# A change to a kernel

A Trainium2 kernel in raw Bass. Each change is traced through the code before it is run; then its result is given, and at the end why.

## The inputs

From the reference program:

~~~python
D_MODEL = 1024
BATCH = 1
SEQ = 256
DEPTH = 2
CTX_LEN = 256
GRID_W = 64
N_MOD = 9
D_FF = 2816
EPS = 1e-6
A_HEADS = 4
A_HEAD_DIM = 128
A_WIDTH = A_HEADS * A_HEAD_DIM
MLSTM_CHUNK = 128
CONV_W = 3
B_GROUPS = 4
B_GROUP_DIM = 128
B_WIDTH = B_GROUPS * B_GROUP_DIM
SGU_CHUNK = 128
EVEN_IN = 4 * A_WIDTH + 4 * A_HEADS + 2 * B_WIDTH
EVEN_MIX = A_WIDTH + B_WIDTH
C_HEADS = 16
C_KV_HEADS = 4
C_GROUP = C_HEADS // C_KV_HEADS
C_HEAD_DIM = 64
WINDOW = 128
ATTN_BLOCK = 128
ODD_QKV = (C_HEADS + 2 * C_KV_HEADS) * C_HEAD_DIM
ROPE_BASE = 10000.0
N_EVEN = (DEPTH + 1) // 2
N_ODD = DEPTH // 2
f32 = jnp.float32
DEPTH_2 = 1
N_ATTN_HEADS = 16
QK_NOPE_DIM = 64
QK_ROPE_DIM = 32
V_HEAD_DIM = 64
Q_LORA_RANK = 384
KV_LORA_RANK = 256
ROPE_THETA = 10000.0
Q_BLOCK = 128
ATTN_SCALE = (QK_NOPE_DIM + QK_ROPE_DIM) ** -0.5
N_SSD_HEADS = 16
SSD_HEAD_DIM = 64
SSD_GROUPS = 2
HEADS_PER_GROUP = N_SSD_HEADS // SSD_GROUPS
SSD_STATE = 128
SSD_CONV = 5
SSD_CHUNK = 128
FFN_CONV = 3
def setup_inputs(seed=0):
    out = dict(first_inputs(seed))
    for name, value in second_inputs(seed + 1).items():
        if name != "x":
            out[name + "_2"] = value
    return out
def setup_inputs(seed=0):
    import zlib
    import numpy as np
    out = dict(_drawn_inputs(seed))
    spreads = {}
    factors = {'mlstm_norm': 8.0,
     'sgu_norm': 6.77,
     'sgu_b': 3.428,
     'attn_sink': 25.867,
     'q_norm_2': 8.0,
     'ssd_conv_b_2': 5.676,
     'ssd_d_2': 7.098,
     'ffn_conv_b_2': 8.0}
    for name, (base, spread) in spreads.items():
        noise = np.random.default_rng([zlib.crc32(name.encode()), seed]).standard_normal(out[name].shape)
        drawn = base * np.exp(spread * noise) if base else spread * noise
        out[name] = __import__('jax').numpy.asarray(drawn.astype(out[name].dtype))
    for name, factor in factors.items():
        out[name] = (out[name] * factor).astype(out[name].dtype)
    return out
~~~

## The kernel

This version passes the check below. Parts that the changes do not touch are left out, as marked.

~~~python
from contextlib import ExitStack
from itertools import count
import numpy as np
import concourse.bass as bass
from concourse import mybir
ALU = mybir.AluOpType
ACT = mybir.ActivationFunctionType
AX = mybir.AxisListType
F32 = mybir.dt.float32
F32R = mybir.dt.float32r
P = 128
D = 1024
KD = D // P
SEQ = 256
TOK = 2 * SEQ
TT = TOK // P
X_TILES = SEQ // P
EPS = 1e-6
F = 2816
# ... lines 20 to 22 left out
HEADS = 4
HEAD = 128
# ... lines 25 to 29 left out
C_DIM = 64
ROPE_BASE = 10000.0
GRID_W = 64
M_HEADS = 16
NOPE = 64
ROPE = 32
QD = NOPE + ROPE
V_DIM = 64
Q_RANK = 384
KV_RANK = 256
HEADS_AT_ONCE = 4
S_HEADS = 16
S_DIM = 64
# ... lines 43 to 48 left out
CHUNK = 2048
# ... lines 50 to 63 left out
def shape_constants():
# ... lines 65 to 69 left out
    turn = np.zeros((P, P), np.float32)
# ... lines 71 to 81 left out
    row = (np.arange(SEQ) // GRID_W).astype(np.float32)
    col = (np.arange(SEQ) % GRID_W).astype(np.float32)
# ... lines 84 to 91 left out
    axis = ROPE // 2
# ... lines 93 to 103 left out
class Line:
    def __init__(self, semaphore):
        self.semaphore, self.count, self.steps, self.passed = semaphore, 0, [], {}
    def wait(self, *marks):
        for m in marks:
# ... lines 109 to 113 left out
            if self.passed.get(id(m.semaphore), 0) < m.value:
                self.passed[id(m.semaphore)] = m.value
                self.steps.append((None, m.semaphore, m.value))
    def do(self, emit, *after, counted=True):
        self.wait(*after)
        if counted:
            self.count += 1
            self.steps.append((emit, self.semaphore, 1))
        else:
            self.steps.append((emit, None, 0))
        return Mark(self.semaphore, self.count)
    def load(self, out, in_, semaphore, value, *after):
        self.wait(*after)
        self.steps.append((lambda e: e.dma_start(out, in_), semaphore, 16))
        return Mark(semaphore, value)
    def last(self):
# ... lines 130 to 140 left out
        self.free = [(b, ()) for b in buffers]
    def take(self):
        return self.free.pop(0)
    def give(self, buffer, *last_use):
        self.free.append((buffer, last_use))
class Chunk:
    pass
class Program:
    def __init__(self, nc, dram, mem, sems, order):
        self.nc, self.dram, self.mem, self.sems = nc, dram, mem, sems
        self.PE, self.ACT, self.DVE, self.SP, self.POOL = (Line(sems[n]) for n in ("pe", "act", "dve", "sp", "pool"))
        self.banks = Buffers(mem["banks"])
        self.temps = Buffers(mem["temps"])
        self.columns = Buffers(mem["columns"])
# ... lines 155 to 157 left out
        self.chunks = {}
# ... lines 159 to 165 left out
    def tt(self, out, a, b, op, *after, line=None):
        return (line or self.DVE).do(lambda e: e.tensor_tensor(out, a, b, op), *after)
# ... lines 168 to 176 left out
    def act(self, out, in_, func, *after, **kw):
        return self.ACT.do(lambda e: e.activation(out, in_, func, **kw), *after)
    def mm(self, out, lhs, rhs, start, stop, *after, counted=False):
        return self.PE.do(lambda e: e.matmul(out, lhs, rhs, start=start, stop=stop, skip_group_check=True),
                          *after, counted=counted)
    def turn(self, out, in_, *after, counted=False):
        ident = self.mat("ident")[0:in_.shape[0], 0:in_.shape[0]]
        return self.PE.do(lambda e: e.transpose(out, in_, ident), *after, counted=counted)
# ... lines 185 to 188 left out
        return self.mm(out, wl, xh, False, stop, counted=counted)
# ... lines 190 to 192 left out
    def vec(self, name, i=0, n=1):
        at = VECTORS[name][0] + i
        return self.mem["vectors"][:, at:at + n]
    def mat(self, name):
        at = MATRICES.index(name) * P
# ... lines 198 to 220 left out
        name, at, width, parts = self.order[i]
# ... lines 222 to 230 left out
        c.ready = self.split(c.hi, c.lo, c.raw, c.landed, self.split_free[s])
        self.raw_free[slot] = c.ready
    def next_chunk(self, name, at, width, parts=True):
# ... lines 234 to 265 left out
        per = D // 256
        self.side += [(name, k, sec, q, pair, dest, bias, sections) for sec in sections for q in range(per)]
    def side_step(self, n=1):
        for _ in range(n):
            if not self.side:
                return
            name, k, sec, q, pair, dest, bias, _ = self.side.pop(0)
# ... lines 273 to 286 left out
    def end_side(self):
        if self.side_open is None:
            return
        row, ready, dest, bias, at = self.side_open
        self.side_open = None
        bank, free = self.banks.take()
# ... lines 293 to 306 left out
    def add_squares(self, bank, i, count, squares, *after):
        rows = slice(32 * (i % 4), 32 * (i % 4) + 32)
        return self.mm(bank[rows, 0:squares.shape[1]], self.mat("ones")[:, 0:32], squares, i < 4,
                       i + 4 >= count, *after, counted=True)
    def rstd(self, bank, count, n, width, *after):
        rows = 32 * min(count, 4)
        sums, free = self.temps.take()
        m = self.act(sums[0:rows, 0:n], bank[0:rows, 0:n], ACT.Copy, *after, free)
        self.banks.give(bank, m)
        total, free = self.banks.take()
        tiles = n // P
        for tt in range(tiles):
# ... lines 319 to 321 left out
        col, free = self.columns.take()
# ... lines 323 to 326 left out
        wide, free = self.banks.take()
# ... lines 328 to 330 left out
    def spread(self, bank, columns, tiles, *after):
        for tt in range(tiles):
            m = self.mm(bank[:, tt * P:(tt + 1) * P], columns[:, tt:tt + 1].broadcast_to((P, P)),
                        self.mat("ident"), True, True, *after, counted=tt == tiles - 1)
        return m
    def norm_of(self, tiles, n, width, *after):
        bank, free = self.banks.take()
# ... lines 338 to 350 left out
        sq, free = self.temps.take()
# ... lines 352 to 370 left out
        ready, scaled = [], []
# ... lines 372 to 391 left out
    def project(self, name, at, ktiles, cols, n, sources, ready, finish, first=True, last=True,
                banks=None, tokens=False, col0=0):
        chunk = self.next_chunk(name, at, ktiles * cols)
        hi = chunk.hi.rearrange("p (k n) -> p k n", k=ktiles)
        lo = chunk.lo.rearrange("p (k n) -> p k n", k=ktiles)
        out = []
        for t in range(cols // P):
            bank, free = self.banks.take() if banks is None else banks[t]
            for k in range(ktiles):
                c = slice(t * P, (t + 1) * P)
                xh, xl = sources(k)
                m = self.mm3(bank[:, 0:n], (hi[:, k, c], lo[:, k, c]), (xh, xl), first and k == 0,
                             last and k == ktiles - 1, chunk.ready, free, ready[k] if ready else None,
                             counted=k == ktiles - 1)
            out.append((bank, m))
        self.done_with(chunk, m)
        if last:
            for t, (bank, m) in enumerate(out):
                finish(t, bank, m)
        return out
    def project_group(self, specs, n, sources, ready):
        opened = []
        for name, at, cols, finish in specs:
# ... lines 415 to 427 left out
        for _, _, banks, finish in opened:
            for t, (bank, m) in enumerate(banks):
                finish(t, bank, m)
    def project_tokens(self, name, at, ktiles, cols, tiles, sources, ready, finish, view=None):
        chunk = self.next_chunk(name, at, ktiles * cols) if view is None else view
        hi = chunk.hi.rearrange("p (k n) -> p k n", k=ktiles)
        lo = chunk.lo.rearrange("p (k n) -> p k n", k=ktiles)
        for pair in range(len(tiles) // 2):
            bank, free = self.banks.take()
            for j in range(2):
                tt = tiles[2 * pair + j]
                for k in range(ktiles):
                    xh, xl = sources(k, tt)
                    m = self.mm3(bank[:, j * cols:(j + 1) * cols], (xh, xl), (hi[:, k, :], lo[:, k, :]), k == 0,
                                 k == ktiles - 1, chunk.ready, free, ready[k] if ready else None,
                                 counted=k == ktiles - 1)
            if pair == len(tiles) // 2 - 1:
                self.done_with(chunk, m)
            finish(pair, bank, m)
    def n_parts(self, k, n=TOK):
        return self.mem["n_hi"][:, k, 0:n], self.mem["n_lo"][:, k, 0:n]
    def add_gated(self, bank, m, k, gate, n, final=True):
# ... lines 450 to 458 left out
        ready = self.norm(self.mod_scale(dest, secs[1]), self.mod_scale(dest, secs[0]), n)
# ... lines 460 to 462 left out
        t, free = self.temps.take()
# ... lines 464 to 468 left out
    def hidden(self, w_in, w_out, n, ready, gate, finish):
# ... lines 470 to 484 left out
        def outward(half):
# ... lines 486 to 498 left out
            for j in tiles:
                self.a_free[placed[j][0]] = self.PE.last()
# ... lines 501 to 503 left out
        self.project_group([(w_in[0], w_in[1] + j, 2 * P, lambda t, bank, m, j=j: found[j].__setitem__(t, (bank, m)))
# ... lines 505 to 513 left out
    def even_mixer(self, dest):
        mem = self.mem
        n = TOK
        self.barrier()
        ready = self.norm(self.mod_scale(dest, 4), self.mod_scale(dest, 3), n)
# ... lines 519 to 522 left out
        src = lambda k: self.n_parts(k)
        src_t = lambda k, tt: (mem["n_hi"][:, k, tt * P:(tt + 1) * P], mem["n_lo"][:, k, tt * P:(tt + 1) * P])
        def conv(base, out):
            def finish(t, bank, m):
# ... lines 527 to 530 left out
                w = lambda tap: self.vec("conv", tap * 8 + tile)
                m = self.act(x[:, :], bank[:, :], ACT.Copy, m, free, scale=w(1))
                m = self.stt(xv[:, :, 1:SEQ], bv[:, :, 0:SEQ - 1], w(0), xv[:, :, 1:SEQ], ALU.mult, ALU.add, m)
                m = self.stt(xv[:, :, 0:SEQ - 1], bv[:, :, 1:SEQ], w(2), xv[:, :, 0:SEQ - 1], ALU.mult, ALU.add, m)
                self.banks.give(bank, m)
                m = self.act(out[:, tile % 4, :], x[:, :], ACT.Silu, m)
                self.temps.give(x, m)
            return finish
        small = mem["small"]
        gates = small[:, 0:TT * 16].rearrange("p (t g) -> p t g", t=TT)
        gate_marks, u_marks, vb_marks = [], [], []
        def store_u(t, bank, m):
# ... lines 543 to 553 stand in the diff
                             bank[:, :].rearrange("p (t n) -> p t n", t=2), ACT.Gelu_apprx_tanh, m)
                self.banks.give(bank, m)
                vb_marks.append(m)
# ... lines 557 to 563 stand in the diff
            self.project("even_in", c, KD, 256, n, src, ready, conv(2 * c, q_t))
        gv = gates.rearrange("p t (d w h) -> p t d w h", d=2, w=2)
        lf, e1, c_col, tmp = (small[:, i:i + 8 * TT].rearrange("p (t d h) -> p t d h", t=TT, d=2)
                              for i in (96, 128, 160, 192))
        m = self.log_one_plus_exp(lf, e1, gv[:, :, :, 1, :], -1.0, gate_marks, tmp)
        m_lf = self.ts(lf, lf, -1.0, None, ALU.mult, None, m)
        ss = small[:, 64:64 + TT]
        for tt in range(TT):
# ... lines 572 to 574 left out
        m = self.act(ss, ss, ACT.Sqrt, m, scale=1.0 / W_B, bias=mem["eps"][:, 0:1])
        m = self.DVE.do(lambda e: e.reciprocal(ss, ss), m)
        for tt in range(TT):
            m_vb = self.ts(vb[:, tt, :], vb[:, tt, :], ss[:, tt:tt + 1], None, ALU.mult, None, m)
        for c in range(2, 4):
            self.project("even_in", c, KD, 256, n, src, ready, conv(2 * c, k_t))
        bank, free = self.banks.take()
        bv = bank[:, 0:8 * TT].rearrange("p (t d h) -> p t d h", t=TT, d=2)
        for tt in range(TT):
            for d in range(2):
                tri = self.mat(("tri_f", "tri_b")[d])
                m = self.mm(bv[:, tt, d, :], tri, lf[:, tt, d, :], True, True, m_lf, free,
# ... lines 587 to 590 left out
        for g in range(GROUPS_B):
            bank, free = self.banks.take()
            for tt in range(TT):
                m = self.mm(bank[:, tt * P:(tt + 1) * P], vb[:, tt, g * P:(g + 1) * P], ws_t[:, g, :], True, True,
                            m_vb, tables, free, counted=tt == TT - 1)
            t, free = self.temps.take()
            m = self.stt(t[:, :].rearrange("p (t c) -> p t c", t=TT), bank[:, :].rearrange("p (t c) -> p t c", t=TT),
                         self.vec("sgu", g), sb[:, g, :].unsqueeze(1).broadcast_to((P, TT, P)), ALU.mult, ALU.add,
# ... lines 599 to 602 left out
            b_marks.append(m)
        for c in range(2):
            def store_v(pair, bank, m, c=c):
                m = self.act(v[:, 2 * pair:2 * pair + 2, c * 256:(c + 1) * 256],
                             bank[:, :].rearrange("p (t n) -> p t n", t=2), ACT.Copy, m)
# ... lines 608 to 613 left out
        n_used = self.PE.last()
# ... lines 615 to 618 left out
        ready = self.head_norms(mem["e_vb"], o_t)
        for c in range(4):
            self.project("even_out", c, KD, 256, n, src, ready,
                         lambda t, bank, mk, c=c: self.add_gated(bank, mk, 2 * c + t, self.mod_scale(dest, 5), n))
        self.barrier()
    def head_norms(self, h_sum, o_t):
        mem = self.mem
        m_in = self.DVE.last()
        sum_bank, free = self.banks.take()
        for h in range(HEADS):
            sq, sq_free = self.temps.take()
            m = self.act(sq[:, :], h_sum[:, h, :], ACT.Square, sq_free, m_in)
            m_sum = self.mm(sum_bank[32 * h:32 * h + 32, :], self.mat("ones")[:, 0:32], sq[:, :], True, True, m, free,
                            counted=True)
            self.temps.give(sq, m_sum)
        sums, free = self.temps.take()
        m = self.act(sums[:, :], sum_bank[:, :], ACT.Copy, m_sum, free)
        self.banks.give(sum_bank, m)
        cols, free = self.banks.take()
        pick = self.mat("ident").rearrange("p (h x) -> p h x", h=HEADS)[:, :, 0]
        for tt in range(TT):
            m_col = self.mm(cols[:, 4 * tt:4 * tt + 4], sums[:, tt * P:(tt + 1) * P], pick, True, True, m, free,
                            counted=tt == TT - 1)
        self.temps.give(sums, m_col)
        inv = mem["small"][:, 96:96 + TT * HEADS].rearrange("p (t h) -> p t h", t=TT)
        m = self.act(inv, cols[:, 0:TT * HEADS].rearrange("p (t h) -> p t h", t=TT), ACT.Sqrt, m_col,
                     scale=1.0 / HEAD, bias=mem["eps"][:, 0:1])
        self.banks.give(cols, m)
        m_inv = self.DVE.do(lambda e: e.reciprocal(inv, inv), m)
        ready = []
        for h in range(HEADS):
            bank, free = self.banks.take()
            m = self.spread(bank, inv[:, :, h], TT, m_inv, free)
            t, free = self.temps.take()
            m = self.tt(t[:, :], bank[:, :], h_sum[:, h, :], ALU.mult, m, free)
            self.banks.give(bank, m)
            m = self.stt(t[:, :], t[:, :], self.vec("mnorm", h), o_t[:, h, :], ALU.mult, ALU.mult, m)
            m = self.split(mem["n_hi"][:, h, :], mem["n_lo"][:, h, :], t[:, :], m, m_in)
# ... lines 657 to 662 stand in the diff
        m = self.act(e1, e1, ACT.Exp, m)
        m = self.ts(tmp, e1, 1.0, None, ALU.add, None, m)
        ln = self.act(out, tmp, ACT.Ln, m)
        m = self.stt(e1, tmp, 1.0, e1, ALU.subtract, ALU.subtract, m)
        r = self.DVE.do(lambda e: e.reciprocal(tmp, tmp), m, ln)
        m = self.tt(e1, e1, tmp, ALU.mult, r)
        m = self.tt(out, out, e1, ALU.subtract, m, ln)
        m = self.ts(tmp, x, sign, 0.0, ALU.mult, ALU.max, m)
        return self.tt(out, out, tmp, ALU.add, m)
    def mlstm(self, q_t, k_t, v, lf, c_col, m_cols):
        mem, small = self.mem, self.mem["small"]
        h_sum = mem["e_vb"]
        scale = HEAD ** -0.5
        order = ([2, 3, 0, 1], [3, 2, 1, 0])
        state = [mem["e_c0"], mem["e_c1"]]
        n_state = [small[:, 200 + 4 * d:204 + 4 * d] for d in range(2)]
        m_state = [[small[:, 208 + 4 * (2 * d + i):212 + 4 * (2 * d + i)] for i in range(2)] for d in range(2)]
        wide = lambda ap: ap.rearrange("p (h t) -> p h t", h=HEADS)
        ones, ident = self.mat("ones"), self.mat("ident")
        tiles = Buffers(mem["e_tiles"])
# ... lines 683 to 686 left out
        m_ready = [self.DVE.do(lambda e, d=d: e.memset(m_state[d][0], 0.0), m_cols) for d in range(2)]
        s_ready = [None, None]
# ... lines 689 to 691 left out
        def each_head(emit):
            for h in range(HEADS):
                m = emit(h, slice(h * P, (h + 1) * P), h == HEADS - 1)
            return m
        def item(d, step):
            tt = order[d][step]
            cols = slice(tt * P, (tt + 1) * P)
            tri, mask = self.mat(("tri_f", "tri_b")[d]), self.mat(("mask_f", "mask_b")[d])
            end = P - 1 if d == 0 else 0
            m_prev, m_next = m_state[d][step % 2], m_state[d][(step + 1) % 2]
            more = step < TT - 1
            b_bank, free = self.banks.take()
            each_head(lambda h, at, last: self.mm(b_bank[:, at], lf[:, tt, d, h:h + 1].broadcast_to((P, P)), tri,
                                                  True, True, free, m_cols))
            c_bank, free = self.banks.take()
            mc = each_head(lambda h, at, last: self.mm(c_bank[:, at], c_col[:, tt, d, h:h + 1].broadcast_to((P, P)),
                                                       ident, True, True, free, m_cols, counted=last))
            yield
            big_m, free = tiles.take()
            for h in range(HEADS):
                o, i = big_m[:, h * P:(h + 1) * P], c_bank[:, h * P:(h + 1) * P]
                if d == 1:
                    o, i = o[:, ::-1], i[:, ::-1]
                m_max = self.running_max(o, i, m_prev[:, h:h + 1], mc, free, m_ready[d])
            self.banks.give(c_bank, m_max)
            prev_ready = m_ready[d]
            m_end = wide(big_m[:, :])[:, :, end]
# ... lines 719 to 725 stand in the diff
                            ALU.subtract, m_max, free)
            w = small[:, 224 + 4 * (2 * d + step % 2):228 + 4 * (2 * d + step % 2)]
            m_w = self.tt(w, c_col[:, tt, d, :], m_end, ALU.subtract, m_max, w_used[d][step])
            s_bank, free = self.banks.take()
            m_s = each_head(lambda h, at, last: self.mm(s_bank[:, at], k_t[:, h, cols], q_t[:, h, cols], True, True,
                                                        free, counted=last))
            yield
            m_dec = each_head(lambda h, at, last: self.act(dec[:, at], dec[:, at], ACT.Exp, m_dec,
                                                           bias=c_col[:, tt, d, h:h + 1]))
            inter, free2 = tiles.take()
            m_int = each_head(lambda h, at, last: self.act(inter[:, at], big_m[:, at], ACT.Exp, m_max, free2,
# ... lines 737 to 743 stand in the diff
                m_k = each_head(lambda h, at, last: self.turn(kt_bank[:, at], k_t[:, h, cols], free3, counted=last))
            yield
            s, free4 = tiles.take()
            m_sc = self.stt(s[:, :], s_bank[:, :], scale, dec[:, :], ALU.mult, ALU.mult, m_s, m_dec, free4)
            self.banks.give(s_bank, m_sc)
            tiles.give(dec, m_sc)
            if step:
                qi, free5 = tiles.take()
                m_qi = self.tt(wide(qi[:, :]), q_t[:, :, cols], wide(inter[:, :]), ALU.mult, m_int, free5)
            if more:
                kw, free6 = tiles.take()
                m_w = self.ts(w, w, scale, None, ALU.mult, None, m_w)
                m_kw = self.tt(wide(kw[:, :]), wide(kt_bank[:, :]), w.unsqueeze(2).broadcast_to((P, HEADS, P)),
                               ALU.mult, m_k, m_w, free6)
                w_used[d][step + 2] = m_kw
                self.banks.give(kt_bank, m_kw)
            yield
            num, free7 = self.banks.take()
            den, free8 = self.banks.take()
            for h in range(HEADS):
                at = slice(h * P, (h + 1) * P)
# ... lines 765 to 782 stand in the diff
                    m_c = self.mm(n_loc[:, h:h + 1], kw[:, at], ones[:, 0:1], True, True,
                                  counted=h == HEADS - 1)
                tiles.give(kw, m_c)
                fade = wide(inter[:, :])[:, :, end]
                st = state[d]
                if step == 0:
                    m = self.copy(st[:, :, :], wide(c_loc[:, :]), m_c)
                    m = self.copy(n_state[d], n_loc[:, 0:HEADS], m_c)
                else:
                    m = self.tt(st[:, :, :], st[:, :, :], fade.unsqueeze(2).broadcast_to((P, HEADS, P)), ALU.mult,
                                m_d, m_int)
                    m2 = self.tt(n_state[d], n_state[d], fade, ALU.mult, m_d)
                    m = self.tt(st[:, :, :], st[:, :, :], wide(c_loc[:, :]), ALU.add, m, m_c)
                    m = self.tt(n_state[d], n_state[d], n_loc[:, 0:HEADS], ALU.add, m2)
                s_ready[d] = m
                self.banks.give(c_loc, m)
# ... lines 799 to 813 stand in the diff
            yield
            if h_first[tt]:
                m = self.tt(wide(r[:, :]), wide(r[:, :]), wide(num[:, :]), ALU.mult, m)
                m = self.tt(h_sum[:, :, cols], h_sum[:, :, cols], wide(r[:, :]), ALU.add, m, h_first[tt])
            else:
                m = self.tt(h_sum[:, :, cols], wide(r[:, :]), wide(num[:, :]), ALU.mult, m)
# ... lines 820 to 822 left out
        self.interleave([item(d, step) for step in range(TT) for d in range(2)], 2, 2)
        done = (self.PE.last(), self.ACT.last(), self.DVE.last())
        for tile, _ in lent:
            self.temps.give(tile, *done)
    def running_max(self, out, in_, start, *after):
        zeros = self.mem["zeros"][:, 0:1].broadcast_to((P, P))
        return self.DVE.do(lambda e: e.tensor_tensor_scan(out, zeros, in_, start, ALU.add, ALU.max), *after)
# ... lines 830 to 840 left out
    def rope(self, out, bank, m, rows, cos, sin, turn, *after):
        x, free = self.temps.take()
        m = self.act(x[0:rows, 0:SEQ], bank[0:rows, 0:SEQ], ACT.Copy, m, free)
        self.banks.give(bank, m)
        self.rope_from(out, x, m, rows, cos, sin, turn, *after)
    def rope_from(self, out, x, m, rows, cos, sin, turn, *after):
        bank, free = self.banks.take()
        m = self.mm(bank[0:rows, 0:SEQ], turn[0:rows, 0:rows], x[0:rows, 0:SEQ], True, True, m, free, counted=True)
        m = self.tt(x[0:rows, SEQ:TOK], bank[0:rows, 0:SEQ], sin[0:rows, :], ALU.mult, m, *after)
        self.banks.give(bank, m)
        m = self.tt(x[0:rows, 0:SEQ], x[0:rows, 0:SEQ], cos[0:rows, :], ALU.mult, m)
        m = self.tt(out, x[0:rows, 0:SEQ], x[0:rows, SEQ:TOK], ALU.add, m)
        self.temps.give(x, m)
        return m
    def softmax(self, bank, m, scale, sink, out, out_free, done):
        col, free = self.columns.take()
# ... lines 857 to 862 left out
        p, free = self.temps.take()
        m = self.act(p[:, :], bank[:, :], ACT.Exp, m, free, scale=scale, bias=top, accum_out=total)
        self.banks.give(bank, m)
        if sink is not None:
            m2 = self.act(col[:, 2:3], sink[0], ACT.Exp, bias=top)
# ... lines 868 to 874 left out
        t_bank, free = self.banks.take()
        for k in range(TT):
            m2 = self.turn(t_bank[:, k * P:(k + 1) * P], p[:, k * P:(k + 1) * P], m, free, counted=k == TT - 1)
# ... lines 878 to 881 left out
    def odd_mixer(self, dest):
        mem = self.mem
        self.barrier()
        ready = self.norm(self.mod_scale(dest, 4), self.mod_scale(dest, 3), TOK)
# ... lines 886 to 889 left out
        src_t = lambda k, tt: (mem["n_hi"][:, k, tt * P:(tt + 1) * P], mem["n_lo"][:, k, tt * P:(tt + 1) * P])
# ... lines 891 to 908 left out
        def head(kv, qb, j, shared):
            low = (kv % 2) * C_DIM
            rows = slice(low, low + C_DIM)
# ... lines 912 to 939 left out
            m = self.split(mem["n_hi"][rows, tiles, at], mem["n_lo"][rows, tiles, at],
                           t[rows, :].rearrange("p (j q) -> p j q", j=4), m, n_read)
            self.temps.give(t, m)
            out_ready.append(m)
# ... lines 944 to 950 left out
        for c in range(4):
            self.project("odd_out", c, KD, 256, SEQ, lambda k: self.n_parts(k, SEQ), [m] * KD,
                         lambda t, bank, mk, c=c: self.add_gated(bank, mk, 2 * c + t, self.mod_scale(dest, 5), SEQ))
        self.barrier()
    def second_mixer(self, dest):
        mem, small = self.mem, self.mem["small"]
        wsc = small[:, 0:2 * KD].rearrange("p (k s) -> p k s", k=KD)
        m = self.tt(wsc, dest[:, KD:2 * KD, :], self.vec("mix_pre", 0, KD).unsqueeze(2).broadcast_to((P, KD, 2)),
                    ALU.mult, self.DVE.last())
        self.barrier()
        ready = self.norm(lambda k, s: wsc[:, k, s:s + 1], self.mod_scale(dest, 0), TOK, m)
        tables = self.SP.load(mem["stage"][:, 0:2 * SEQ], self.dram["mla_tables"], self.sems["stage"], 48)
        cos, sin = mem["stage"][:, 0:SEQ], mem["stage"][:, SEQ:2 * SEQ]
        src = lambda k: self.n_parts(k)
        src_x = lambda k: self.n_parts(k, SEQ)
        src_t = lambda k, tt: (mem["n_hi"][:, k, tt * P:(tt + 1) * P], mem["n_lo"][:, k, tt * P:(tt + 1) * P])
        cq, ckv, kr = (mem["m_cqh"], mem["m_cql"]), (mem["m_ckh"], mem["m_ckl"]), mem["m_kr"]
        z_t, xs_t, b_t, c_t = mem["m_z"], mem["m_xs"], mem["m_b"], mem["m_c"]
        def latent(banks, n, weight, width, parts):
            inv, m = self.norm_of([b[:, 0:n] for b, _ in banks], n, width, [mk for _, mk in banks])
            for k, (bank, _) in enumerate(banks):
                t, free = self.temps.take()
                e = self.ts(t[:, 0:n], bank[:, 0:n], self.vec(weight, k), None, ALU.mult, None, free)
# ... lines 974 to 978 left out
            return e
        found = []
        for c in range(2):
            self.project("in_q", c, KD, (256, P)[c], SEQ, src_x, ready, lambda t, bank, m: found.append((bank, m)))
        m_cq = latent(found, SEQ, "q_norm", Q_RANK, cq)
# ... lines 984 to 996 stand in the diff
            return finish
        for c in range(4):
            self.project("in_z", c, KD, 256, SEQ, src_x, ready, store_z(c))
        def conv(base, n):
            def finish(t, bank, m):
# ... lines 1002 to 1006 left out
                w = lambda tap: self.vec("sconv_w", tap * 12 + tile)
                m = self.act(x[:, 0:n], bank[:, 0:n], ACT.Identity, m, free, scale=w(2),
                             bias=self.vec("sconv_b", tile))
                for tap in (0, 1, 3, 4):
                    off = tap - 2
                    o = slice(max(0, -off), SEQ - max(0, off))
                    i = slice(max(0, off), SEQ - max(0, -off))
                    m = self.stt(xv[:, :, o], bv[:, :, i], w(tap), xv[:, :, o], ALU.mult, ALU.add, m)
                self.banks.give(bank, m)
                out = xs_t[:, tile, 0:n] if tile < 8 else b_t[:, tile - 8, 0:n] if tile < 10 else c_t[:, tile - 10, :]
                m = self.act(out, x[:, 0:n], ACT.Silu, m)
                self.temps.give(x, m)
            return finish
# ... lines 1020 to 1031 stand in the diff
        self.latent_attention(cq, ckv, kr, cos, sin)
        self.barrier()
        mix = mem["m_mix"]
        parts = lambda k: (mem["y_hi"][:, k, :], mem["y_lo"][:, k, :])
        for q in range(4):
            banks = None
            for i in range(2):
                banks = self.project("mix_out", 2 * q + i, KD, 256, SEQ, lambda k, i=i: parts(8 * i + k), None,
                                     lambda t, bank, m, q=q: self.banks.give(
                                         bank, self.act(mix[:, 2 * q + t, :], bank[:, 0:SEQ], ACT.Copy, m)),
                                     first=i == 0, last=i == 1, banks=banks)
        self.post_norm(mix, dest, 2, "mix_post")
    def post_norm(self, mix, dest, sec, weight, last=False):
        small = self.mem["small"]
        gw = small[:, 0:KD]
        m0 = self.tt(gw, dest[:, sec * KD:(sec + 1) * KD, 0], self.vec(weight, 0, KD), ALU.mult, self.DVE.last())
        inv, m = self.norm_of([mix[:, k, :] for k in range(KD)], SEQ, D, self.ACT.last(), self.DVE.last())
        h = self.mem["h"]
        for k in range(KD):
            e = self.stt(mix[:, k, :], mix[:, k, :], gw[:, k:k + 1], inv[:, 0:SEQ], ALU.mult, ALU.mult, m, m0)
            self.h_ready[k] = self.tt(h[:, k, 0:SEQ], h[:, k, 0:SEQ], mix[:, k, :], ALU.add, e)
            if not last:
                self.add_square(k, SEQ)
        self.banks.give(inv, e)
    def ssd(self, dt):
        mem, small = self.mem, self.mem["small"]
        xs_t, b_t, c_t, z_t = mem["m_xs"], mem["m_b"], mem["m_c"], mem["m_z"]
        xs, bt, y, state, xd = mem["s_xs"], mem["s_b"], mem["s_y"], mem["s_state"], mem["s_xd"]
        cb = mem["s_cb"]
        at = 64 + 32 * TT
        da = small[:, at:at + 32 * TT].rearrange("p (t g) -> p t g", t=TT)
        col = small[:, at + 128:at + 256].rearrange("p (t g) -> p t g", t=TT)
        e1 = small[:, at + 256:at + 384].rearrange("p (t g) -> p t g", t=TT)
        neg_a = small[:, 0:32]
        m = self.log_one_plus_exp(da, e1, dt, 1.0, [], col)
        m = self.DVE.do(lambda e: e.tensor_copy(dt, da), m)
        m2 = self.act(neg_a, self.vec("a_log", 0, 32), ACT.Exp)
        m2 = self.ts(neg_a, neg_a, -1.0, None, ALU.mult, None, m2)
        m_da = self.tt(da, dt, neg_a.unsqueeze(1).broadcast_to((P, TT, 32)), ALU.mult, m, m2)
        bank, free = self.banks.take()
        for tt in range(TT):
            for d in range(2):
                g = slice(tt * 32 + d * 16, tt * 32 + d * 16 + 16)
# ... lines 1075 to 1078 left out
        for tt in range(TT):
# ... lines 1080 to 1091 left out
        bank, free = self.banks.take()
        for tt in range(X_TILES):
# ... lines 1094 to 1102 left out
        bank, free = self.banks.take()
# ... lines 1104 to 1112 left out
        spread = lambda ap, k: ap.rearrange("p (k h) -> p k h", k=k).unsqueeze(3).broadcast_to((P, k, 4, S_DIM))
# ... lines 1114 to 1122 left out
        def outputs(d, step, quad):
# ... lines 1124 to 1136 left out
            m2 = self.tt(wide(dec[:, :]), wide(a_bank[:, :]), mask.unsqueeze(1).broadcast_to((P, 4, P)), ALU.add, m,
                         free, m3)
            self.banks.give(a_bank, m2)
            for j in range(4):
                o, c = slice(j * P, (j + 1) * P), d * 16 + 4 * quad + j
                m2 = self.act(dec[:, o], dec[:, o], ACT.Exp, m2, m_col, bias=col[:, tt, c:c + 1])
# ... lines 1143 to 1145 left out
            m2 = self.tt(wide(dec[:, :]), wide(dec[:, :]), cbv[:, tt, g, :].unsqueeze(1).broadcast_to((P, 4, P)),
# ... lines 1147 to 1167 left out
        def update(d, step):
# ... lines 1169 to 1176 left out
            for g in range(S_GROUPS):
                bank, free = self.banks.take()
                m2 = self.mm(bank[:, :], bt[:, tt, g * P:(g + 1) * P], xd[d][:, 2 * g:2 * g + 2, :], True, True, m,
# ... lines 1180 to 1190 left out
        for step in range(TT):
# ... lines 1192 to 1209 left out
    def latent_attention(self, cq, ckv, kr, cos, sin):
        mem = self.mem
        buffers = Buffers(mem["l_p"])
        turn = self.mat("turn")
# ... lines 1214 to 1234 left out
        def keys(g, h):
# ... lines 1236 to 1247 left out
            m2 = self.copy(k_g[NOPE:QD, h, :], kr[NOPE:QD, :], group_free(g))
# ... lines 1249 to 1267 left out
        def head(g, h, qb):
# ... lines 1269 to 1276 left out
            rows = slice((h % 2) * V_DIM, (h % 2) * V_DIM + V_DIM)
# ... lines 1278 to 1304 left out
    def second_ffn(self, dest):
        mem, small = self.mem, self.mem["small"]
        wsc = small[:, 16:16 + KD]
        m = self.tt(wsc, dest[:, 4 * KD:5 * KD, 0], self.vec("ffn_pre", 0, KD), ALU.mult, self.DVE.last())
        ready = self.norm(lambda k, s: wsc[:, k:k + 1], self.mod_scale(dest, 3), SEQ, m)
        acc = mem["f_out"]
        def gate(j, n, g_bank, g_mark, u_bank, u_mark):
            t, free = self.temps.take()
            w = lambda tap: self.vec("fconv_w", tap * KF + j)
            m = self.act(t[:, 0:n], g_bank[:, 0:n], ACT.Identity, g_mark, free, scale=w(1),
                         bias=self.vec("fconv_b", j))
# ... lines 1316 to 1332 left out
    def compose(self):
# ... lines 1334 to 1340 left out
        self.DVE.wait(zero)
# ... lines 1342 to 1378 left out
        ctx_in = self.SP.load(h[:, :, SEQ:TOK], dram["ctx_2"], sems["h"], 32, self.barrier())
# ... lines 1380 to 1390 left out
    def ffn_with_gate(self, w_in, i, w_out, o, dest, secs, n):
        ready = self.norm(self.mod_scale(dest, secs[1]), self.mod_scale(dest, secs[0]), n)
        state = {"halved": False}
        def finish(k, bank, m, final):
            if not state["halved"]:
                state["halved"] = True
                self.section(dest, secs[2], ALU.mult, 0.5)
                self.DVE.wait(self.DVE.last())
# ... lines 1399 to 1471 left out
    mem["banks"] = [nc.alloc_psum_tensor(f"bank{i}", [P, 512], F32) for i in range(8)]
# ... lines 1473 to 1496 left out
def chunks(w, cols, width=None):
    kt, n = w.shape[0] // P, w.shape[1] // cols
    out = w.reshape(kt, P, n, cols).transpose(2, 1, 0, 3).reshape(n, P, kt * cols)
    if width and width > kt * cols:
        out = np.pad(out, ((0, 0), (0, 0), (0, width - kt * cols)))
    return out
def inward_chunks(w):
    g, u = w[:, :F].reshape(D, KF, P), w[:, F:].reshape(D, KF, P)
    return chunks(np.stack([g, u], axis=2).reshape(D, 2 * F), 2 * P)
def outward_chunks(w):
    out = []
    for half in range(2):
        rows = w[half * F // 2:(half + 1) * F // 2]
        for q in range(D // 256):
            part = rows[:, q * 256:(q + 1) * 256]
            out += [chunks(part[:6 * P], 256, 6 * 256), chunks(part[6 * P:], 256, 6 * 256)]
    return np.concatenate(out)
def features(v):
    return v.reshape(-1, P).T
def kernel(**inputs):
# ... lines 1517 to 1520 left out
    on_all = lambda v: np.broadcast_to(v.reshape(1, -1), (P, v.size))
    vectors = {
# ... lines 1523 to 1530 left out
        "c": np.concatenate([features(a[x]) for x in ("c", "c_ctx", "c_2", "c_ctx_2")], axis=1),
        "gate_b": on_all(a["mlstm_gate_b"]), "sink": on_all(a["attn_sink"]), "dt_b": on_all(a["ssd_dt_bias_2"]),
        "a_log": on_all(a["ssd_a_log_2"]),
    }
    vectors = np.concatenate([vectors[x] for x in VECTORS], axis=1)
    stream = lambda x: x[0].T.reshape(KD, P, SEQ).transpose(1, 0, 2)
    heads = [4 * kv + j for g in range(2) for j in range(4) for kv in (2 * g, 2 * g + 1)]
    qkv, q_cols = a["odd_w_qkv"][0], C_HEADS * C_DIM
    odd_q = qkv[:, :q_cols].reshape(D, C_HEADS, C_DIM)[:, heads].reshape(D, q_cols)
    odd_out = a["odd_w_out"][0].reshape(C_HEADS, C_DIM, D)[heads].reshape(q_cols, D)
    w_in, even = a["w_in_2"][0], a["even_w_in"][0]
# ... lines 1542 to 1548 stand in the diff
        "tokens": np.concatenate([stream(a["x"]), stream(a["ctx"])], axis=2), "ctx_2": stream(a["ctx_2"]),
        "even_tables": np.concatenate([a["sgu_ws"][0].transpose(2, 0, 1).reshape(P, 4 * P),
                                       on_all(a["sgu_b"])], axis=1),
        "ada": np.concatenate([chunks(w, 256) for w in a["ada_w"]]),
        "mod_2": chunks(a["w_mod_2"][0], 256),
# ... lines 1554 to 1567 stand in the diff
                            axis=1).reshape(8, P, CHUNK),
        "up": inward_chunks(a["w_up_2"][0]), "down": outward_chunks(a["w_down_2"][0]),
    }
    arrays = {k: np.ascontiguousarray(v) for k, v in arrays.items()}
    nc = bacc.Bacc("TRN2", target_bir_lowering=False, num_devices=1)
    dram = {k: nc.dram_tensor(k, v.shape, F32, kind="ExternalInput").ap() for k, v in arrays.items()}
# ... lines 1574 to 1576 left out
    return got.transpose(2, 1, 0).reshape(1, SEQ, D)
~~~

## The check

Each version is built for the chip and then run in the instruction-level simulator with its race detector on. The run must end, and the outputs must be finite and agree with the reference within bounds. A version can fail by a data race, a semaphore race, a deadlock, NaN or inf, wrong values, a read of memory that it has not written, or a refusal by the build. The simulator fills memory that was never written with NaN and refuses most reads of bytes that still belong to an earlier tile. The race detector takes semaphore waits and drains, with what follows from them, as order. Queue order serves between TensorE's matmuls and transposes, except in the row-tile case below; on another engine it does not order a compute instruction's write after an earlier compute instruction's read, whatever the distance. It also counts as data races, when nothing orders them, two engines on one PSUM bank and 32-partition quadrant, reads included; two matmuls from different row tiles of one tiling mode into one bank and quadrant; and two Pool instructions in which different Q7 cores both read or both write the same 16 partitions, the cores being counted from each operand's start partition. A wait on an engine's compute instruction covers its earlier compute instructions. Most reads of SBUF or PSUM bytes last written under another tensor's name are refused, padding included.

## Change 1, to the kernel above

~~~diff
--- before.py
+++ after.py
@@ -543,11 +543,8 @@
             m = self.act(u_t[:, t, :], bank[:, :], ACT.Gelu_apprx_tanh, m)
             self.banks.give(bank, m)
             u_marks.append(m)
-        def store_gates(pair, bank, m):
-            e = self.tt(gates[:, 2 * pair:2 * pair + 2, :], bank[:, 0:32].rearrange("p (t g) -> p t g", t=2),
-                        self.vec("gate_b", 0, 16).unsqueeze(1).broadcast_to((P, 2, 16)), ALU.add, m)
-            self.banks.give(bank, e)
-            gate_marks.append(e)
+        def store_gates(t, bank, m):
+            gate_marks.append(self.columns_of(bank, m, slice(0, 16), gates, "gate_b"))
         def store_vb(c):
             def finish(pair, bank, m):
                 m = self.act(vb[:, 2 * pair:2 * pair + 2, c * 256:(c + 1) * 256],
@@ -557,7 +554,7 @@
             return finish
         self.project_group([("even_in", 8 + c, 256, lambda t, bank, m, c=c: store_u(2 * c + t, bank, m))
                             for c in range(2)], n, src, ready)
-        self.project_tokens("even_gates", 0, KD, 16, range(TT), src_t, ready, store_gates)
+        self.project("even_gates", 0, KD, P, n, src, ready, store_gates)
         for c in range(2):
             self.project_tokens("even_in", 10 + c, KD, 256, range(TT), src_t, ready, store_vb(c))
         for c in range(2):
@@ -657,6 +654,20 @@
             self.temps.give(t, m)
             ready.append(m)
         return ready + [m] * (KD - HEADS)
+    def columns_of(self, bank, m, rows, out, bias):
+        n = rows.stop - rows.start
+        x, free = self.temps.take()
+        m = self.act(x[rows, :], bank[rows, :], ACT.Copy, m, free)
+        self.banks.give(bank, m)
+        turned, free = self.banks.take()
+        for tt in range(TT):
+            m2 = self.turn(turned[:, tt * n:(tt + 1) * n], x[rows, tt * P:(tt + 1) * P], m, free,
+                           counted=tt == TT - 1)
+        self.temps.give(x, m2)
+        m = self.tt(out, turned[:, 0:TT * n].rearrange("p (t g) -> p t g", t=TT),
+                    self.vec(bias, 0, n).unsqueeze(1).broadcast_to((P, TT, n)), ALU.add, m2)
+        self.banks.give(turned, m)
+        return m
     def log_one_plus_exp(self, out, e1, x, sign, after, tmp):
         m = self.ts(tmp, x, -1.0, None, ALU.mult, None, *after, self.DVE.last())
         m = self.tt(e1, tmp, x, ALU.min, m)
@@ -719,7 +730,10 @@
             m_ready[d] = self.tt(m_next, wide(b_bank[:, :])[:, :, end], m_end, ALU.add, m_max,
                                  m_prev_used[d][step])
             floor, free = tiles.take()
-            m_floor = self.tt(floor[:, :], b_bank[:, :], big_m[:, :], ALU.add, m_max, free)
+            for h in range(HEADS):
+                rows = slice(32 * h, 32 * h + 32)
+                m_floor = self.tt(floor[rows, 0:P], b_bank[rows, h * P:(h + 1) * P], big_m[rows, h * P:(h + 1) * P],
+                                  ALU.add, m_max, free)
             self.banks.give(b_bank, m_floor, m_ready[d])
             dec, free = tiles.take()
             m_dec = self.tt(wide(dec[:, :]), mask.unsqueeze(1).broadcast_to((P, HEADS, P)), wide(big_m[:, :]),
@@ -737,7 +751,7 @@
                                                            prev_ready, scale=-1.0, bias=m_prev[:, h:h + 1]))
             m_prev_used[d][step + 1] = m_int
             m_w = self.act(w, w, ACT.Exp, m_w)
-            m_floor = self.act(floor[0:1, :], floor[0:1, :], ACT.Exp, m_floor, scale=-1.0)
+            m_floor = self.act(floor[:, 0:P], floor[:, 0:P], ACT.Exp, m_floor, scale=-1.0)
             tiles.give(big_m, m_int, m_w)
             if more:
                 kt_bank, free3 = self.banks.take()
@@ -765,18 +779,19 @@
                 self.mm(num[:, at], v[:, tt, at], s[:, at], True, step == 0, free7, m_sc)
                 if step:
                     self.mm(num[:, at], state[d][:, h, :], qi[:, at], False, True, m_qi, s_ready[d])
-                m_d = self.mm(den[:, h:h + 1], s[:, at], ones[:, 0:1], True, step == 0, free8)
-                if step:
-                    m_d = self.mm(den[:, h:h + 1], qi[:, at], n_state[d][:, h:h + 1], False, True)
-                m_d = self.mm(den[:, 4 + h:5 + h], floor[0:1, at], ones[0:1, 0:1], True, True, m_floor,
-                              counted=h == HEADS - 1)
+            for h in range(HEADS):
+                m_d = self.mm(den[32 * h:32 * h + 32, 0:P], ones[:, 0:32], s[:, h * P:(h + 1) * P], True, step == 0,
+                              free8, counted=h == HEADS - 1)
+            if step:
+                for h in range(HEADS):
+                    m_d = self.mm(den[32 * h:32 * h + 32, 0:P], n_state[d][:, h:h + 1].broadcast_to((P, 32)),
+                                  qi[:, h * P:(h + 1) * P], False, True, counted=h == HEADS - 1)
             tiles.give(s, m_d)
-            tiles.give(floor, m_d)
             if step:
                 tiles.give(qi, m_d)
             if more:
                 c_loc, free9 = self.banks.take()
-                n_loc = den[:, 8:12]
+                n_loc = den[:, P:P + HEADS]
                 for h in range(HEADS):
                     at = slice(h * P, (h + 1) * P)
                     self.mm(c_loc[:, at], kw[:, at], v[:, tt, at], True, True, m_kw, free9)
@@ -799,15 +814,17 @@
                 tiles.give(inter, m)
             else:
                 tiles.give(inter, m_int, self.DVE.last())
-            col, free11 = self.columns.take()
-            m = self.act(col[:, 0:8], den[:, 0:8], ACT.Abs, [m_c, s_ready[d]] if more else m_d, free11)
-            self.banks.give(den, m, s_ready[d] if more else None)
-            m = self.tt(col[:, 0:4], col[:, 0:4], col[:, 4:8], ALU.max, m)
-            m = self.DVE.do(lambda e: e.reciprocal(col[:, 0:4], col[:, 0:4]), m)
+            rden, free11 = tiles.take()
+            m = self.act(rden[:, 0:P], den[:, 0:P], ACT.Abs, [m_c, s_ready[d]] if more else m_d, free11)
+            self.banks.give(den, m)
+            m = self.tt(rden[:, 0:P], rden[:, 0:P], floor[:, 0:P], ALU.max, m, m_floor)
+            tiles.give(floor, m)
+            m = self.DVE.do(lambda e: e.reciprocal(rden[:, 0:P], rden[:, 0:P]), m)
             yield
             r_bank, free12 = self.banks.take()
-            m = self.spread(r_bank, col, HEADS, m, free12)
-            self.columns.give(col, m)
+            m = each_head(lambda h, at, last: self.mm(r_bank[:, at], ident[:, 32 * h:32 * h + 1].broadcast_to((P, P)),
+                                                      rden[:, 0:P], True, True, m, free12, counted=last))
+            tiles.give(rden, m)
             r, free13 = tiles.take()
             m = self.act(r[:, :], r_bank[:, :], ACT.Copy, m, free13)
             self.banks.give(r_bank, m)
@@ -984,13 +1001,14 @@
         found = []
         self.project("in_kv", 0, KD, 256, TOK, src, ready, lambda t, bank, m: found.append((bank, m)))
         m_ckv = latent(found, TOK, "kv_norm", KV_RANK, ckv)
-        def store_kr(t, bank, m):
+        dt = small[:, 64:64 + 32 * TT].rearrange("p (t g) -> p t g", t=TT)
+        def store_dt_kr(t, bank, m):
             e = self.act(kr[:, :], bank[:, :], ACT.Copy, m)
-            self.banks.give(bank, e)
+            self.m_dt = self.columns_of(bank, e, slice(0, 2 * S_HEADS), dt, "dt_b")
             x, free = self.temps.take()
             e = self.act(x[0:QD, 0:SEQ], kr[0:QD, 0:SEQ], ACT.Copy, e, free)
             self.m_kr = self.rope_from(kr[0:QD, 0:SEQ], x, e, QD, cos, sin, self.mat("turn"), tables)
-        self.project("in_kr", 0, KD, P, TOK, src, ready, store_kr)
+        self.project("in_dt_kr", 0, KD, P, TOK, src, ready, store_dt_kr)
         def store_z(c):
             def finish(t, bank, m):
                 self.banks.give(bank, self.act(z_t[:, 2 * c + t, :], bank[:, 0:SEQ], ACT.Silu, m))
@@ -1020,12 +1038,6 @@
         for c in range(6):
             n = TOK if c < 5 else SEQ
             self.project("in_xbc", c, KD, 256, n, src if c < 5 else src_x, ready, conv(2 * c, n))
-        dt = small[:, 64:64 + 32 * TT].rearrange("p (t g) -> p t g", t=TT)
-        def store_dt(pair, bank, m):
-            e = self.tt(dt[:, 2 * pair:2 * pair + 2, :], bank[:, 0:64].rearrange("p (t g) -> p t g", t=2),
-                        self.vec("dt_b", 0, 32).unsqueeze(1).broadcast_to((P, 2, 32)), ALU.add, m)
-            self.banks.give(bank, e)
-        self.project_tokens("in_dt", 0, KD, 32, range(TT), src_t, ready, store_dt)
         self.barrier()
         self.ssd(dt)
         self.barrier()
@@ -1542,7 +1554,9 @@
     z_at = Q_RANK + KV_RANK + ROPE
     x_at = z_at + D_INNER
     dt_at = x_at + D_INNER + 2 * S_GROUPS * S_STATE
-    kr_at = Q_RANK + KV_RANK - NOPE
+    kr_at = Q_RANK + KV_RANK
+    dt_kr = np.concatenate([w_in[:, dt_at:], np.zeros((D, NOPE - 2 * S_HEADS), np.float32),
+                            w_in[:, kr_at:kr_at + ROPE], np.zeros((D, P - QD), np.float32)], axis=1)
     gates_at = 4 * W_A
     arrays = {
         "matrices": square, "vectors": vectors, "odd_tables": odd, "mla_tables": mla,
@@ -1554,14 +1568,13 @@
         "ffn_in": np.concatenate([inward_chunks(w) for w in a["ffn_w_in"].reshape(4, D, 2 * F)]),
         "ffn_out": np.concatenate([outward_chunks(w) for w in a["ffn_w_out"].reshape(4, F, D)]),
         "even_in": chunks(np.concatenate([even[:, :gates_at], even[:, gates_at + 16:]], axis=1), 256),
-        "even_gates": chunks(even[:, gates_at:gates_at + 16], 16),
+        "even_gates": chunks(np.pad(even[:, gates_at:gates_at + 16], ((0, 0), (0, P - 16))), P),
         "even_out": chunks(a["even_w_out"][0], 256),
         "odd_q": chunks(odd_q, 256), "odd_kv": chunks(qkv[:, q_cols:], 256), "odd_out": chunks(odd_out, 256),
         "in_q": np.concatenate([chunks(w_in[:, :256], 256), chunks(w_in[:, 256:Q_RANK], P, CHUNK)]),
         "in_kv": chunks(w_in[:, Q_RANK:Q_RANK + KV_RANK], 256),
-        "in_kr": chunks(w_in[:, kr_at:kr_at + P], P),
+        "in_dt_kr": chunks(dt_kr, P),
         "in_z": chunks(w_in[:, z_at:x_at], 256), "in_xbc": chunks(w_in[:, x_at:dt_at], 256),
-        "in_dt": chunks(w_in[:, dt_at:], 32),
         "q_up": chunks(a["w_q_up_2"][0], HEADS_AT_ONCE * QD),
         "kv_up": chunks(a["w_kv_up_2"][0], HEADS_AT_ONCE * P),
         "mix_out": np.stack([chunks(a["w_out_2"][0][i * D:(i + 1) * D], 256) for i in range(2)],
~~~

### Trace

1. The diff, in order.
   - Even gates: `store_gates` now takes (t, bank, m) and calls `columns_of`. The projection becomes `project("even_gates", 0, KD, P, ...)`, one bank [128, 512].
   - New `columns_of`: a temp, two banks one after the other, four transposes, one DVE add into `out`.
   - `floor`: four DVE adds into `floor[32h:32h+32, 0:P]` replace one [128, 512] add. The exponential covers `floor[:, 0:P]`.
   - `den`: per head a 32-row strip [32, 128] instead of columns. `n_loc` moves to columns 128 to 131.
   - Tail: `rden`, a tile from `tiles`, replaces `col`; `floor` is given back later; the spread uses a column of `ident`.
   - Second mixer: dt and kr share one projection, `in_dt_kr`; dt is written early, and `store_dt` is removed.
   - Host: `dt_kr`, the padded `even_gates`; `in_kr` and `in_dt` are gone.

2. Host shapes. `dt_kr` has 32 dt columns, NOPE - 32 = 32 zeros, 32 rope columns, and 128 - 96 = 32 zeros: 128 in all. So dt is in bank rows 0 to 31 and rope in rows 64 to 95. The old `kr_at` was 64 columns lower, which also put rope in rows 64 to 95. `np.pad` makes the gates [1024, 128]; `chunks(..., P)` gives [1, 128, 1024], and `project` asks for `ktiles * cols` = 1024. The chunk order's construction is left out; the names agree between the calls and `arrays`.

3. `columns_of` for gates. `x[0:16, :]` is written by ACT from `bank[0:16, :]` after the counted PE mark. Four turns follow: the input is `x[0:16, tt*128:...]`, [16, 128]; `turn` slices the identity to [16, 16]; the output is `turned[:, 16tt:16tt+16]`, [128, 16]. Do four starts in one bank destroy one another? The Trainium skill (PSUM page) says that a start clears bits and not data over the zero region, and nothing accumulates here, so the earlier outputs stay. All four use the same row start, so no two different row tiles meet in the bank. The last turn is counted and the add waits for it. The add has one PSUM input and one SBUF input, and writes [P, 4, 16] into `gates`. All 64 columns of `turned` have been written. For dt the same holds with n = 32 and 128 columns.

4. Releases there. `bank` goes back with the ACT mark, `x` with the PE mark, `turned` with the DVE mark. In `store_dt_kr` the first ACT copy into `kr` also reads `bank`; only the second ACT mark is given. It is later on ACT and waits for `e`, so it covers both reads. `gate_marks` holds one DVE mark, which `log_one_plus_exp` unpacks.

5. Is `floor` still the right quantity? `b_bank` is lf broadcast over the stationary columns times `tri`, so every row is alike; `c_bank`, scanned into `big_m`, is alike by row too. Rows 32h to 32h+31 can therefore hold head h. For h = 0, 1 and 3 the rows start at 0, 32 and 96, and the operands share those partitions. The last `m_floor` covers the four adds. ACT then reads all of `floor[:, 0:P]`, all written. `big_m` is released by `m_int` and the ACT `m_w`; the latter waits for a DVE subtraction issued after the four adds, so their reads are covered.

6. `den` values. `ones[:, 0:32]` against `s[:, at]` gives sums over keys as a function of query, in 32 equal rows. For step > 0, `n_state[d][:, h:h+1]` broadcast to (128, 32) against `qi` adds the state term.
   Does a start in one head clear another's partial sum? The zero region is bank × quadrant; head h writes only quadrant h, and all four starts come before the four accumulations. Head 3's start clears quadrant 3 only. The 128-row `n_loc` starts come after the last accumulation, and clear bits alone. No clash.

7. Waits on those matmuls. `num` waits for `m_sc`, and for `m_qi` and `s_ready[d]` when step > 0, earlier on the PE line. `den` itself waits `free8`. `n_state` is written before `s_ready[d]`, its last DVE mark. At step 0 `m_d` is the first loop's counted last; otherwise the second loop's. The later multiplication of `n_state` waits for `m_d`, which covers the read. K is 128 throughout, so TensorE queue order serves for the one bank.

8. Bank sharing on `den`. While `more`, DVE reads `n_loc` and ACT then reads `den[:, 0:P]`. Could both be in the bank at once? The `Abs` waits `[m_c, s_ready[d]]`, and `s_ready[d]` is the `n_loc` consumer. On the last step there is no `n_loc`, and `m_d` suffices. `give(den, m)` drops `s_ready[d]`, but the ACT mark already follows it, so the order carries over.

9. Tile `rden`. ACT writes columns 0 to 127 after `free11`; DVE takes the maximum with `floor` after `m` and `m_floor`, then the reciprocal in place after that. `floor` is given with the maximum's mark, its last reader. All 128 rows are valid. The deferred lambda captures `rden`, which each item assigns once.

10. Does the tile list run out? Per item, held tiles: after segment 1, three (`big_m`, `floor`, `dec`); the segment 2 peak is four; the segment 3 peak with state is five (`floor`, `inter`, `s`, `qi`, `kw`). In segment 4 `s`, `qi`, `kw` and `inter` are returned before `rden` is taken: `floor` plus `rden` is two. Across the next yield one tile stays where none did, and `r` is taken after `rden` is returned. An old pairing of five with three already needs eight, and the old `r` beside them makes nine; `rden`, returned before `r` is taken, makes nine as well. The list's size and `interleave` are left out, but the printed counts do not raise the peak for items two segments apart.

11. Does the early release of `inter` still order its ACT write at step 0? `m_c` follows `m_kw`, which follows the ACT exponential of `w`, issued after `m_int`. Covered.

12. The spread. `ident[:, 32h:32h+1]` broadcast as stationary selects row 32h of `rden`: `r_bank[m, q] = rden[32h, q]`. The layout [feature, query] matches `num`. The rows multiplied by zero hold other heads' reciprocals, finite where the old ones were, since the maximum with the same floor is the divisor. `rden` is given with the last counted matmul.

13. Early dt. `dt` is `small[:, 64:192]`; `wsc` is columns 0 to 15. The printed code between it and `ssd` (z, convolution, latent) uses temps and banks, not those columns. Earlier users are behind the mixer's barrier. `ssd` starts after another barrier, and its first DVE operation waits `self.DVE.last()`, so the unused `m_dt` costs nothing. In `kr`, the printed consumer copies rows `NOPE:QD` only, so dt in rows 0 to 31 is finite clutter. The `turn` matrix is partly left out; rows 0 to 63 held other unrelated values before.

14. Weighing. No fault was found in values, order or operand forms. The riskiest new access is the quadrant accumulation in `den` followed by the ACT read; it closes with `m_d` and `[m_c, s_ready[d]] if more else m_d`. What remains is the unseen tile count and chunk order. The forecast is a pass.

Verdict before the run: it passes the check (chance of passing: 85 in 100).

### Result

The version passed the check.

## Why change 1 passed

A near version failed with a data race:

~~~text
PsumBankConflict: PSUM bank conflict (core 0): PE WRITE(bank1) and the earlier PE WRITE(bank1) both use PSUM bank 1, partitions 0-31, and nothing orders them: the earlier instruction is PE instruction #2975 and engine PE is only synchronized with PE instructions through #2968. PSUM collision: two Tensor Engine matmuls from different row tiles (stationary operands at SBUF partitions 0 and 32, tiling mode 32x128) write the same PSUM bank quadrant (partitions 0-127 and 0-127) without ordering. The PE array runs different row tiles of one tiling mode concurrently; on trn2 this is NRT error 1004 (PSUM_COLLISION) at 4 or more fp32 columns per matmul and silently wrong sums at 1-2 columns.
[cut]
~~~

From that version to this one:

~~~diff
--- before.py
+++ after.py
@@ -823,7 +823,6 @@
             yield
             r_bank, free12 = self.banks.take()
-            m = each_head(lambda h, at, last: self.mm(r_bank[:, at], ones[32 * h:32 * h + 1, :],
-                                                      rden[32 * h:32 * h + 1, 0:P], True, True, m, free12,
-                                                      counted=last))
+            m = each_head(lambda h, at, last: self.mm(r_bank[:, at], ident[:, 32 * h:32 * h + 1].broadcast_to((P, P)),
+                                                      rden[:, 0:P], True, True, m, free12, counted=last))
             tiles.give(rden, m)
             r, free13 = tiles.take()
~~~

The change could most easily have broken where each head's strip of `rden` is spread into `r_bank`. Head h lies on rows 32h to 32h+31, so reading only `rden[32 * h:32 * h + 1, 0:P]` is tempting. The near version did so, with `ones[32 * h:32 * h + 1, :]` as stationary operand. Heads 0 and 1 then start at partitions 0 and 32, and all heads write partitions 0-127 of one bank.

The message names those partitions, mode 32x128 and two PE writes to bank 1; that bank 1 was `r_bank` is likely, and only these lines differ. The rule is in the check, the message and the Trainium skill's PSUM page: TensorE queue order does not serve across row tiles of one tiling mode in one bank quadrant.

The passing line contracts all 128 rows: `ident[:, 32 * h:32 * h + 1].broadcast_to((P, P))` against `rden[:, 0:P]`. Both operands start at partition 0 for every head, and the identity column picks row 32h. Every row of `rden` is written first, by ACT and then DVE.

The `den` strips differ in column tile, not row tile: `ones[:, 0:32]` and the broadcast `n_state` both start at partition 0. Each head's start clears bits in its own quadrant only.

On a chip. No chip run of this version is shown, and a pass in the simulator leaves that open.

The trace in hindsight. The forecast was right, but its deciding ground was `den`, in steps 6 to 8. Step 12 proved the spread's values and never asked about row tiles there, although step 3 had asked it of the transposes. That was the place where the near version broke.

Step 10 is false in its segment numbers. It says "after segment 1, three (`big_m`, `floor`, `dec`)", but the first `yield` comes before `big_m, free = tiles.take()`. The three stand after the second segment, the peak of four is in the third, the five are reached in the fourth, and `rden` is taken in the fifth.

Step 13 is wrong in one detail: it places `latent` between the early dt write and `ssd`, but both `latent(...)` calls stand before `self.project("in_dt_kr", ...)`. Its conclusion about `small[:, 64:192]` does not depend on that.

Step 10 also rested on a tile list and an `interleave` that are left out. The pass settles those for the simulator, and likewise the chunk order.

To carry over. When per-head results move to 32-partition strips, check the start partition of every matmul operand that reads them: one-row operands at 0 and 32 are different row tiles and must not write one bank quadrant unordered, while a full 128-row contraction with a selecting column avoids this.
